# A change to a kernel

A Trainium2 kernel in Tile. Each change is traced through the code before it is run; then its result is given, and at the end why.

## The inputs

From the reference program:

~~~python
D_MODEL = 1024
BATCH = 1
SEQ = 512
DEPTH = 2
N_MIXERS = 4
RMS_EPS = 1e-6
LN_EPS = 1e-5
NEG_INF = -1e30
BIG = 1e9
D_FF = -(-8 * D_MODEL // (3 * 256)) * 256
CONV_WIDTH = 31
NSA_HEAD_DIM = 64
NSA_HEADS = D_MODEL // NSA_HEAD_DIM
NSA_KV_GROUPS = 4
NSA_CMP_BLOCK = 32
NSA_CMP_STRIDE = 16
NSA_SLC_BLOCK = 64
NSA_TOP_N = 16
NSA_LOCAL_BLOCKS = 2
NSA_WINDOW = 512
NSA_Q_CHUNK = 32
NSA_PROJ = NSA_HEADS * NSA_HEAD_DIM + 6 * NSA_KV_GROUPS * NSA_HEAD_DIM + 3 * NSA_HEADS
ROPE_THETA = 500000.0
ROPE_DIMS = NSA_HEAD_DIM // 4
S5_GROUP = 16
S5_STATE = 64
S5_N_GROUPS = D_MODEL // S5_GROUP
POOL_WINDOWS = (2, 4, 8, 16)
POOL_GROUP = D_MODEL // len(POOL_WINDOWS)
kernel_name = 'hybrid_conv_nsa_s5_pool_trunk'
~~~

The reference program's inputs, by name, type and shape:

~~~text
x: float32 [1, 512, 1024]
positions: int32 [512]
norm_mix: float32 [2, 1024]
norm_ffn: float32 [2, 1024]
ffn_w_in: float32 [2, 1024, 5632]
ffn_w_out: float32 [2, 2816, 1024]
conv_w_in: float32 [1, 1024, 2048]
conv_b_in: float32 [1, 2048]
conv_w_dw: float32 [1, 31, 1024]
conv_b_dw: float32 [1, 1024]
conv_ln_g: float32 [1, 1024]
conv_ln_b: float32 [1, 1024]
conv_w_out: float32 [1, 1024, 1024]
nsa_w_in: float32 [1, 1024, 2608]
nsa_q_gain: float32 [1, 64]
nsa_k_gain: float32 [1, 3, 64]
nsa_cmp_pos: float32 [1, 2, 32, 64]
nsa_cmp_w1: float32 [1, 2, 2048, 64]
nsa_cmp_b1: float32 [1, 2, 64]
nsa_cmp_w2: float32 [1, 2, 64, 64]
nsa_w_out: float32 [1, 1024, 1024]
s5_lam_re: float32 [0, 64, 64]
s5_lam_im: float32 [0, 64, 64]
s5_log_step: float32 [0, 64]
s5_b_re: float32 [0, 64, 64, 16]
s5_b_im: float32 [0, 64, 64, 16]
s5_c_re: float32 [0, 64, 16, 64]
s5_c_im: float32 [0, 64, 16, 64]
s5_d: float32 [0, 1024]
s5_w_glu: float32 [0, 1024, 2048]
s5_b_glu: float32 [0, 2048]
pool_w: float32 [0, 4, 256, 256]
pool_scale: float32 [0, 1024]
~~~

## The kernel

This version passes the check below. Parts that the changes do not touch are left out, as marked.

~~~python
import math
from contextlib import ExitStack
import numpy as np
import concourse.bass as bass
import concourse.tile as tile
from concourse import mybir
from concourse._compat import with_exitstack
F32 = mybir.dt.float32
F32R = mybir.dt.float32r
BF16 = mybir.dt.bfloat16
I32 = mybir.dt.int32
AF = mybir.ActivationFunctionType
ALU = mybir.AluOpType
AX = mybir.AxisListType
PSUM = bass.MemoryType.PSUM
P = 128
T = 512
D = 1024
NK = 8
# ... lines 20 to 24 left out
NEG = -1e30
# ... lines 26 to 31 left out
V_QG, V_KG, V_CB = 72, 73, 76
V_INVF, V_SGN, V_ISR, V_NISR = 78, 79, 80, 81
NVEC = 82
C_ID = 0
# ... lines 36 to 43 stand in the diff
NNSA = N_E + 768
DVE_CONV = (0, 1)
PE_CONV = (2, 3, 4, 5, 6, 7)
LN_ORDER = (0, 1)
# ... lines 48 to 53 left out
PH_B = 48
NPH = PH_B + 8 * len(PE_CONV)
# ... lines 56 to 62 left out
BESIDE = {
    2: {"b": "vc w"},
    3: {"b": "w r0 r1"},
    4: {"b": "w r2", 3: "m1 h1"},
    5: {"b": "w i1 f0 r3", 6: "y0 e0"},
# ... lines 68 to 87 stand in the diff
NST = NF - NREG
NB = 7
EARLY = 3
SROWS = tuple(range(3, 11))
# ... lines 92 to 95 left out
ROW_SLOT = {f: ("gah", "gal", "S2", "gbh", "gbl")[i % 5] for i, f in enumerate(RROWS[3:13])}
ROW_AT = {1: (21, 11), **{j: (RROWS[j + 2],) for j in range(2, 11)}}
RAW_AT = {2: 0, 4: 1, 6: 2, 8: 3}
SUM_AT = {3: 0, 5: 1, 7: 2, 9: 3}
FINISHED = 2
TABLES_AT = {8: 0, 9: 1, 10: 2, 11: 3, 12: 4}
# ... lines 102 to 108 stand in the diff
ASIDE = 32
BEFORE_SW = 24
SKEW = 4
def _two_pi_pieces():
    rest, out = 2.0 * math.pi, []
    for _ in range(4):
# ... lines 115 to 117 left out
        out.append(piece)
        rest -= piece
    out.append(float(np.float32(rest)))
    return out
class Ordered:
    def __init__(self, tc, eng, on):
        self.tc, self.eng, self.on = tc, eng, on
    def __getattr__(self, name):
        f = getattr(self.eng, name)
# ... lines 127 to 134 left out
def strands(z, n=T):
    return z.rearrange("p (c a b) -> p c b a", a=2, b=n // 2) if n < z.shape[1] else z.rearrange("p (a b) -> p b a", a=2)
def stored(z, n=T):
    return z.rearrange("p (c a b) -> p c a b", a=2, b=n // 2) if n < z.shape[1] else z.rearrange("p (a b) -> p a b", a=2)
def source(z, n=T):
    return z.rearrange("p (c b a) -> p c a b", a=2, b=n // 2) if n < z.shape[1] else z.rearrange("p (b a) -> p a b", a=2)
@with_exitstack
def trunk(ctx: ExitStack, tc: tile.TileContext, A, out):
    order = [False]
    nc = Engines(tc, order)
    cst = ctx.enter_context(tc.tile_pool(name="cst", bufs=1))
    ctx.enter_context(tc.tile_pool(name="edge", bufs=1, side="right")).tile([P, EDGE], F32, name="edge")
    xp = ctx.enter_context(tc.tile_pool(name="xp", bufs=1))
    wp = ctx.enter_context(tc.tile_pool(name="wp", bufs=3))
    tp = ctx.enter_context(tc.tile_pool(name="tp", bufs=2))
    hx = [ExitStack()]
    hps = [hx[0].enter_context(tc.tile_pool(name="hp", bufs=1, reuse_waits="tile"))]
    cnt = [0]
    def nm(s):
        cnt[0] += 1
        return f"{s}_{cnt[0]}"
# ... lines 156 to 192 left out
    raws, split, los = {}, {}, set()
# ... lines 194 to 205 left out
    def w_dma(i, eng=None):
        if i in raws or i >= len(units):
            return
        ap, cols, _ = units[i]
        t = wp.tile([P, 1024], F32, tag="wr", name=f"wr{i}")
        (eng or nc.sync).dma_start(t[:, :cols], ap)
        raws[i] = t
    def w_hi(i):
# ... lines 214 to 216 left out
        _, cols, c0 = units[i]
        hi = wp.tile([P, 1024], F32R, tag="wh", name=f"wh{i}", bufs=2)[:, c0:]
        lo = wp.tile([P, 1024], F32R, tag="wl", name=f"wl{i}", bufs=2)[:, c0:]
        parted(after(nc.scalar.activation(hi[:, :cols], raws[i][:, :cols], AF.Copy), pin.get(AF)))
        split[i] = (hi, lo)
    def w_lo(i=None):
# ... lines 223 to 226 left out
        hi, lo = split[i]
# ... lines 228 to 251 left out
    cb = cx0.enter_context(tc.tile_pool(name="cb", bufs=1, side="right"))
    ph = cb.tile([P, NPH], F32, name="ph")
# ... lines 254 to 256 left out
    cc = cst.tile([P, NCST], F32, name="cc")
# ... lines 258 to 260 left out
    ident = cc[:, C_ID:C_ID + 128]
# ... lines 262 to 271 left out
        held(nc.tensor.matmul(ps, wh, xh, start=first, stop=False))
        held(nc.tensor.matmul(ps, wh, xl, start=False, stop=False))
        held(nc.tensor.matmul(ps, wl, xh, start=False, stop=last))
# ... lines 275 to 286 left out
    def warm(ps, n, behind=None):
        for _ in range(n):
# ... lines 289 to 296 left out
        held(nc.scalar.activation(put(hh[m]), take(x[m]), AF.Copy, scale=g))
        held(nc.vector.scalar_tensor_tensor(put(hl[m]), take(x[m]), g, put(hh[m]), ALU.mult, ALU.subtract))
    def sum_x(m, acc, eng=None, on_v=False):
# ... lines 300 to 306 left out
    def finish_x(m, gcol, acc, eng=None):
# ... lines 308 to 315 left out
        ps = pool.tile([P, T], F32, tag=tag, name=nm("ssq"))
# ... lines 317 to 359 left out
        ps = pool.tile([P, T], F32, tag=tag, name=nm("pp"))
# ... lines 361 to 369 left out
    def conv_module():
        acc = new_acc()
        with ExitStack() as cx:
            cp = cx.enter_context(tc.tile_pool(name="cp", bufs=1, side="right"))
# ... lines 374 to 399 left out
            def first_w():
                cols = units[0][1]
                state["next"] = 1
                hi, lo = split[0]
# ... lines 404 to 410 left out
            hi, lo = (wp.tile([P, 1024], F32R, tag=t, name=f"{t}0", bufs=2) for t in ("wh", "wl"))
# ... lines 412 to 460 left out
                gr = ct.tile([P, T], F32, tag="A", bufs=3, name=f"gr{i}")
# ... lines 462 to 522 left out
            def conv_ev(i, ps, g0, n):
                ce, nb, _ = sh["g", i]
# ... lines 525 to 538 left out
            def ln_shift(i):
# ... lines 540 to 543 left out
                s2 = cp.tile([P, 8, 64], F32, tag="c", bufs=3, name="s2")[:16]
# ... lines 545 to 552 left out
                q = ct.tile([P, T], F32, tag="A", name=f"lsq{i}", bufs=3)
# ... lines 554 to 557 left out
                    sh["ps"] = pa.tile([P, T], F32, tag="pst", name="lnst", bufs=1)
                for e, z in enumerate((vch[LN_ORDER[n]], q)):
                    r0 = 64 * (n % 2) + 32 * e
                    pe(nc.tensor.matmul(sh["ps"][r0:r0 + 32], onesb[:, :32], z, start=n < 2, stop=n >= NLN - 2))
# ... lines 562 to 680 left out
            po = cx.enter_context(tc.tile_pool(name="po", bufs=6, space=PSUM, reuse_waits="tile"))
# ... lines 682 to 691 left out
                lny[i] = ct.tile([P, T], F32, tag="A", bufs=3, name=f"lny{i}")
# ... lines 693 to 726 left out
    def ffn(acc, gnext, layer, between=None):
        gcol = (V_NF0, V_NF1)[layer]
        H = T // 2
        def pe(ins):
            return ins if order[0] else tc.keep_in_program_order(ins)
        with ExitStack() as cx:
            fp = cx.enter_context(tc.tile_pool(name="fp", bufs=1, side="right", reuse_waits="tile"))
            ft = cx.enter_context(tc.tile_pool(name="ft", bufs=1, side="right", reuse_waits="tile"))
            pm = cx.enter_context(tc.tile_pool(name="fpm", bufs=6, space=PSUM, reuse_waits="tile"))
            pa = cx.enter_context(tc.tile_pool(name="fpa", bufs=2, space=PSUM, reuse_waits="tile"))
# ... lines 737 to 740 left out
            sw = sx.enter_context(tc.tile_pool(name="sw", bufs=1, side="right", reuse_waits="tile"))
# ... lines 742 to 756 left out
            ah, al, ys = {}, {}, {}
# ... lines 758 to 762 left out
            def new_y(f):
                k = f - EARLY - 1
                if f < EARLY or k >= 2 * NK:
                    ys[f] = tp.tile([P, T], F32, tag="sq", name=nm("y"))
                elif k < 0:
                    ys[f] = fp.tile([P, T], F32, tag=f"y{f}", name=nm("y"))
                else:
                    ys[f] = hps[0].tile([P, T], F32, tag=f"h{'hl'[k // NK]}{k % NK}", name=nm("y"))
# ... lines 771 to 786 left out
            def operand_z(c):
# ... lines 788 to 791 left out
                h_, l_ = (ball[:, SKEW + (2 * c + i) * NB * H:SKEW + (2 * c + i + 1) * NB * H] for i in range(2))
# ... lines 793 to 818 left out
            S, S2, raw, part = {}, {}, {}, {}
# ... lines 820 to 825 left out
            def s_pre(n):
                if n < NALL:
                    S[n] = sw.tile([P, 2 * T], F32, tag="S", bufs=3, name=nm("S"))
# ... lines 829 to 836 left out
                    t = S2[n] = sw.tile([P, 2 * T], F32, tag="S2", name=nm("S2"))
                    pe(eng.tensor_tensor(t[:, :T], S[n][:, :T], w[:, :T], ALU.add))
                    pe(eng.tensor_tensor(t[:, T:], t[:, :T], w[:, T:2 * T], ALU.add))
            def s_part(n, key, *of):
                h_ = sw.tile([P, len(of) * T], F32R, tag=key + "h", name=nm("sh"))
                l_ = sw.tile([P, len(of) * T], F32R, tag=key + "l", name=nm("sl"))
# ... lines 843 to 882 left out
            def pair(n, prev):
                q = dict(n=n, a=bank())
                last = n == NST - 1
                w1 = next_w(False)
# ... lines 887 to 899 left out
                c1 = copied(q["a"], "c1")
# ... lines 901 to 937 left out
            def in_turn(*fs):
                def run():
                    for f, *z in fs:
                        f(*z)
# ... lines 942 to 975 left out
            hps[0] = hx[0].enter_context(tc.tile_pool(name="hp", bufs=1, reuse_waits="tile"))
# ... lines 977 to 979 left out
            rh, rw, pss = {}, {}, {}
# ... lines 981 to 990 left out
            def block(c, d, e, neg=False):
                h_, l_, e = stored(bh[c][:, d], H), stored(bl[c][:, d], H), source(e, H)
                if neg:
                    pe(nc.scalar.activation(h_, e, AF.Copy, scale=-1.0))
                    pe(nc.vector.scalar_tensor_tensor(l_, e, -1.0, h_, ALU.mult, ALU.subtract))
                else:
                    pe(nc.scalar.activation(h_, e, AF.Copy))
                    pe(nc.vector.tensor_tensor(l_, e, h_, ALU.subtract))
# ... lines 999 to 1072 left out
            def out_pair(n, prev):
                m0 = 2 * (n - NST)
# ... lines 1075 to 1077 left out
                w1 = next_w(False)
# ... lines 1079 to 1132 left out
    def rope_tables():
# ... lines 1134 to 1155 left out
        def sines():
# ... lines 1157 to 1159 left out
            nc.scalar.activation(cosT, n, AF.Sin, bias=halfpi, scale=-1.0)
        def scaled():
            g.tensor_scalar(sinT, sinT, v(V_SGN), None, ALU.mult)
            g.tensor_scalar(cosT, cosT, v(V_ISR), v(V_NISR), ALU.mult, ALU.add)
        return cosT, sinT, (load, turns, rest, sines, scaled)
    def nsa(acc, cosT, sinT, gnext):
        cx = ExitStack()
# ... lines 1167 to 1180 stand in the diff
            nc.sync.dma_start(z[:, :256], A["cn"][:, N_VM:N_VM + 256])
            ez = [qk.tile([64, T], F32, tag=t, name=nm("cne"), bufs=b) for t, b in (("q2", Q2B), ("sc", 1))]
            for i in range(2):
# ... lines 1184 to 1190 stand in the diff
                nc.gpsimd.memset(e_[64:].bitcast(F32), 0.0)
# ... lines 1192 to 1203 stand in the diff
            return a
        def qk_rs(C, a, n):
            p = C["p"]
            pt = p2.tile([P, 4, n], F32, tag="p2", name=nm("qat"))
            for t in range(4):
                (nc.tensor.matmul(pt[:, t, :], a[:, t * P:(t + 1) * P], C["sel"][:, 64:64 + n], start=True, stop=True))
            y2 = p.tile([P, 4, 2, 32], F32, tag="qy2", name=nm("qy2"))
            nc.gpsimd.memset(y2, 0.0)
            def chain():
                b = p.tile([P, 4 * n], F32, tag="qb", name=nm("qb"))
                nc.vector.scalar_tensor_tensor(b.rearrange("p (t n) -> p t n", t=4),
                                               box["ms"].unsqueeze(2).to_broadcast([P, 4, n]), RMS_EPS, pt,
                                               ALU.mult, ALU.add)
                y = rsqrt(p, b, P, 4 * n, "qr")
                nc.vector.tensor_copy(y2[:, :, :, :n], y.rearrange("p (t n) -> p t n", t=4).unsqueeze(2)
                                      .to_broadcast([P, 4, 2, n]))
# ... lines 1220 to 1239 stand in the diff
        qx = ExitStack()
        qk = pool(qx, "qk", 1, side="right", reuse_waits="tile")
        sx = ExitStack()
        kp = pool(sx, "kp", 1, side="right", reuse_waits="tile")
        w1 = {}
        def load_w1(c):
            t = ap_.tile([P, 2, 8, DH], F32, tag="w1v", name=f"w1_{c}", bufs=2)
            nc.sync.dma_start(t, A["cw1"][c])
            w1[c] = t
        kr = [qk.tile([P, 16, 2, 32], F32, tag="S", name=f"kr{c}", bufs=3) for c in range(2)]
        kb = {}
        C = consts(kp)
        w2 = kp.tile([P, 2, DH], F32, name="w2")
        def loads():
            for c in (1, 0):
                load_w1(c)
                for par in range(2):
                    nc.gpsimd.dma_start(w2[par * 64:par * 64 + 64, c], A["cw2"][c])
        ks, oT = [], []
        box = {}
# ... lines 1260 to 1279 left out
            sqs[e] = (qk.tile([P, T], F32, tag="q2", name=nm("qsq"), bufs=Q2B) if e in (4, 5) else
                      kp.tile([P, T], F32, tag="qsq", name=nm("qsq"), bufs=SQB))
# ... lines 1282 to 1285 left out
        def nsa_hooks():
            def late(m, *sums):
# ... lines 1288 to 1293 left out
            hs = {}
# ... lines 1295 to 1305 left out
        nc.gpsimd.tensor_copy(box["ms"], msq[0])
# ... lines 1307 to 1309 left out
            kb[c] = qk.tile([P, 8, 2, 66], F32, tag="S", name=f"kb{c}", bufs=3)
# ... lines 1311 to 1320 left out
        def behind(f):
            if box.get("steps"):
                later.append(f)
            else:
                f()
        def catch_up(n=9):
            for f in later[:n]:
                f()
            del later[:n]
        def rope_1(e):
            t1s[e] = kp.tile([P, T], F32, tag="t1", name=nm("t1"), bufs=1)
# ... lines 1332 to 1335 left out
        def ssq(ps, cs, sqs, n):
            lead = None
            for c, sq in reversed(list(zip(cs, sqs))):
                g, k = c % 4, c // 4
                z = (nc.tensor.matmul(ps[32 * g:32 * g + 32], C["sel"][:, 32 * k:32 * k + 32], sq, start=k == 0,
# ... lines 1341 to 1365 stand in the diff
                for hf in range(2):
                    for par in range(2):
                        (nc.tensor.matmul(z[par * 64:par * 64 + 64], w1[c][:, hf, q, :], kb[c][:, q, par, hf:hf + 65],
                                            start=q + hf == 0, stop=q + hf == 8))
# ... lines 1370 to 1388 left out
        def cmp_k():
            hid = box["hid", 0][0]
            for a in range(2):
                pk = p2.tile([P, DH], F32, tag="p2", name=nm("pk"))
                for par in range(2):
                    hs = slice(par * 64, par * 64 + 64)
                    nc.tensor.matmul(pk[hs, :32], w2[hs, 0, :], hid[hs, a, :], start=True, stop=True)
                kc = ap_.tile([P, 64], F32, name=f"kcb{a}")
# ... lines 1397 to 1401 left out
        def cmp_v1(a):
            h4 = box["h4", a] = kp.tile([P, 4, 32], F32, tag="h4", name=nm("h4"))
            nc.vector.tensor_copy(h4, box["hid", 1][0][:, a:a + 1, :].to_broadcast([P, 4, 32]))
        def cmp_v2(a):
            pks = box["pk", a] = [p2.tile([P, DH], F32, tag="p2", name=nm("pk")) for _ in range(2)]
            for par in range(2):
                hs = slice(par * 64, par * 64 + 64)
                nc.tensor.matmul(pks[par], box["h4", a][hs].rearrange("p r n -> p (r n)"), w2[hs, 1, :],
                                 start=True, stop=True)
        def cmp_v3(a):
            pks = box["pk", a]
            for jj in range(2):
                vm = kp.tile([P, P], F32, tag="vm", name=nm("vm"))
                for par in range(2):
                    b = jj * 128 + par * 64
                    nc.vector.tensor_tensor(vm[:, par * 64:par * 64 + 64], pks[par], C["z"][:, b:b + 64], ALU.mult)
                vch_ = ap_.tile([P, P], F32R, name=f"vch{a}{jj}")
                vcl_ = ap_.tile([P, P], F32R, name=f"vcl{a}{jj}")
# ... lines 1420 to 1450 stand in the diff
                nc.vector.tensor_reduce(m, s3, AX.X, ALU.max)
                nc.vector.tensor_tensor(s3, s3, m.unsqueeze(2).to_broadcast([P, 16, 32]), ALU.subtract)
                sf = sc.rearrange("p t j n -> p (t j n)")
                behind(lambda: nc.scalar.activation(sf, sf, AF.Exp))
            def soft_c():
                s3 = sc.rearrange("p t j (h n) -> p (t j h) n", h=2)
                l = qk.tile([P, 16], F32, tag="cl", name=nm("cl"), bufs=1)
                nc.vector.tensor_reduce(l, s3, AX.X, ALU.add)
                nc.vector.reciprocal(l, l)
                r0 = 2 * (p % 2)
                gv = gates[:, :, 8 * a:8 * a + 8].rearrange("p t (h r) -> p t r h", h=2)[:, :, r0:r0 + 2, :]
                lv = l.rearrange("p (t j h) -> p t j h", t=4, j=2)
                nc.vector.tensor_tensor(lv, lv, gv, ALU.mult)
# ... lines 1464 to 1482 stand in the diff
                extra[f]()
        def sums(name, cs, n):
            if ("sq", name) not in box:
                box["sq", name] = p2.tile([P, T], F32, tag="O", name=nm("psq"), bufs=1)
# ... lines 1487 to 1504 left out
        for c in range(2):
            extra[f"m{c}"] = lambda c=c: cmp_mlp(c)
            extra[f"h{c}"] = lambda c=c: cmp_hid_a(c)
            extra[f"i{c}"] = lambda c=c: cmp_hid_b(c)
            extra[f"f{c}"] = lambda c=c: cmp_v1(c)
            extra[f"y{c}"] = lambda c=c: cmp_v2(c)
            extra[f"e{c}"] = lambda c=c: cmp_v3(c)
        extra["yc"] = cmp_k
        extra["mv"] = lambda: cmp_move(0)
        extra["sK"] = lambda: (sums("k", range(4), 6), sums("k", (4, 5), 6))
        extra["s6789"] = lambda: sums(0, range(6, 10), 4)
        extra["sABCD"] = lambda: sums(1, range(10, 14), 4)
        for i, (g, n, scale) in enumerate((("k", 12, 1.0), (0, 8, -SCALE), (1, 8, -SCALE))):
            extra[f"a{g}"] = lambda g=g: box.update({("qa", g): qk_sum(C, box["sq", g])})
            extra[f"t{g}"] = lambda g=g, n=n: box.update({("qc", g): qk_rs(C, box["qa", g], n)})
            extra[f"c{g}"] = lambda g=g: box.update({("qr", g): box["qc", g]()})
            extra[f"b{g}"] = lambda g=g, scale=scale: box.update({("qy", g): qk_bc(C, box["qr", g], scale)})
        for e in range(2):
            extra[f"n{e}"] = lambda e=e: (norm_mm(e), norm_x(e))
# ... lines 1524 to 1538 stand in the diff
            if hi:
                w_hi(state["next"] + 1)
            square(e, ps)
        for e in range(2, 14):
            f = BESIDE[e]
            order[0] = True
            if e == 2:
                evacuate(1, pss[1], False)
                w_hi(state["next"] + 1)
                C["split"]()
            else:
                evacuate(e - 1, ps)
            n = state["next"]
            wh, wl = next_w(False)
            ps = px.tile([P, T], F32, tag="px", name=nm("pp"))
            run(f.get("b", ""))
# ... lines 1555 to 1566 left out
        vf = {}
        gates = ap_.tile([P, 4, 48], F32, name="gates")
        def v_mm(wn, pst, k0, n, w, hooks):
            wh, wl = wn
            both = w > 256
            for t in range(4):
                run(hooks[t])
                for k in range(k0, k0 + n):
# ... lines 1575 to 1578 left out
                    for o, (l, r) in enumerate(((hh, wh), (hh, wl), (hl, wh))):
                        nc.tensor.matmul(pst[t], l[k][:, tk], strands(r[:, c], w), start=st and o == 0, stop=sp and o == 2,
                                         skip_group_check=not both)
        def v_evac(hf, pst):
            br = 1 + hf
# ... lines 1584 to 1601 left out
        def sigm_a():
            g2 = gates.rearrange("p a b -> p (a b)")
            nc.vector.tensor_scalar(g2, g2, 80.0, None, ALU.min)
            nc.scalar.activation(g2, g2, AF.Exp)
        def sigm_b():
            g2 = gates.rearrange("p a b -> p (a b)")
            nc.vector.tensor_scalar(g2, g2, 1.0, None, ALU.add)
            nc.vector.reciprocal(g2, g2)
            some = cc[:, C_CMUL:C_CMUL + 128].rearrange("p (t n) -> p t n", t=4)[:, :, :1]
            nc.vector.tensor_tensor(gates[:, :, :16], gates[:, :, :16], some.to_broadcast([P, 4, 16]), ALU.mult)
        extra["ga"] = sigm_a
        extra["gb"] = sigm_b
        pst = [px.tile([P, VW[0]], F32, tag="px", name=nm("pv")) for _ in range(4)]
        gain(13, ps)
        square(13, ps)
# ... lines 1617 to 1708 stand in the diff
            o = ob[j]
            for kc in (2, 3, 1, 0):
# ... lines 1711 to 1718 stand in the diff
            if outs:
                j, o = outs.pop()
                h_ = op.tile([P, T], F32R, tag=f"o{j}", name=nm("oh"))
                l_ = oha.tile([P, T], F32R, name=nm("ol"))
                nc.scalar.activation(stored(h_), source(o), AF.Copy)
                behind(lambda: nc.vector.tensor_tensor(stored(l_), source(o), stored(h_), ALU.subtract))
                oh.append(h_)
                ol.append(l_)
        us = [(j, br) for j in range(8) for br in (1, 2)]
        N = len(us)
        fill_ = list(FILL)
        U = {}
        oh, ol = [], []
        pairs = {}
        def pair_(p, i):
            if i == 0:
# ... lines 1735 to 1741 stand in the diff
            extra[f"w{i}"] = lambda i=i: (w_hi(state["next"] + i), behind(lambda: w_lo(state["next"] + i)))
        extra["cu"] = catch_up
        extra["l"] = weigh_late
        extra["-"] = lambda: None
        def run_fill():
            catch_up()
            if fill_:
                run(fill_.pop(0).replace("+", " "))
# ... lines 1750 to 1822 stand in the diff
            po = pool(cxo, "apo", 8, space=PSUM, **rw)
            acc = new_acc()
            for m in range(NK):
                ps = proj_tile(po, "po", oh, ol)
# ... lines 1827 to 1834 left out
        ox.close()
        sx.close()
        qx.close()
        cx.close()
        return acc
    acc = conv_module()
    cx0.close()
# ... lines 1842 to 1850 left out
    hx[0].close()
def _constants():
    c = np.zeros((P, NCST), np.float32)
# ... lines 1854 to 1860 stand in the diff
        for k in range(6):
            z[32 * (k % 4) + 2 * (k // 4) + i, N_ST + 2 * k + i] = 1.0
            for b in (0, 32):
                z[b + 2 * k + i, N_E + k * 128 + i * 64:N_E + k * 128 + (i + 1) * 64] = 1.0
    n = np.arange(32)
    for t in range(4):
        tok = t * P + p
        ok = (16 * n[None, :] + 31 <= tok[:, None]) & (n[None, :] < NCMP)
        c[:, C_CADD + 64 * t:C_CADD + 64 * t + 64] = np.tile(np.where(ok, 0.0, NEG), (1, 2))
        c[:, C_CMUL + 32 * t:C_CMUL + 32 * t + 32] = ok
    for jj in range(2):
        for par in range(2):
            r0 = jj * 64 + par * 32
            z[r0:r0 + 32, N_VM + jj * 128 + par * 64:N_VM + jj * 128 + par * 64 + 64] = 1.0
    ph = np.zeros((P, NPH), np.float32)
    ph[p, p // 16] = 1.0 / D
# ... lines 1877 to 1880 left out
    return c, z, np.tile(np.eye(16, dtype=np.float32), (8, 1)), ph
# ... lines 1882 to 1884 left out
def _layout(a):
# ... lines 1886 to 1913 left out
    for n, i in enumerate(PE_CONV):
        o["ph"][:, PH_B + 8 * n:PH_B + 8 * n + 8] = np.tile(bdw[i], (8, 1))
# ... lines 1916 to 1921 left out
        for ph in range(8):
# ... lines 1923 to 1992 left out
~~~

## The check

Each version is built for the chip and then run in the instruction-level simulator with its race detector on. The run must end, and the outputs must be finite and agree with the reference within bounds. A version can fail by a data race, a semaphore race, a deadlock, NaN or inf, wrong values, a read of memory that it has not written, or a refusal by the build. The simulator fills memory that was never written with NaN and refuses most reads of bytes that still belong to an earlier tile. Tile gives a tile its slot at its first write; tiles of one tag take their slots in the order in which the code first writes them, while other ready work may be reordered; a deadlock over slots is found when the kernel is built. The race detector takes semaphore waits and drains, with what follows from them, as order. Queue order serves between TensorE's matmuls and transposes, except in the row-tile case below; on another engine it does not order a compute instruction's write after an earlier compute instruction's read, whatever the distance. It also counts as data races, when nothing orders them, two engines on one PSUM bank and 32-partition quadrant, reads included; two matmuls from different row tiles of one tiling mode into one bank and quadrant; and two Pool instructions in which different Q7 cores both read or both write the same 16 partitions, the cores being counted from each operand's start partition. A wait on an engine's compute instruction covers its earlier compute instructions. Most reads of SBUF or PSUM bytes last written under another tensor's name are refused, padding included.

## Change 1, to the kernel above

~~~diff
--- before.py
+++ after.py
@@ -36,8 +36,8 @@
 C_CADD = 128
 C_CMUL = C_CADD + 256
 NCST = C_CMUL + 128
-N_MASK = 0
-N_VM = 128
+N_MK = 0
+N_VM = 512
 N_SEL = N_VM + 256
 N_ST = N_SEL + 64
 N_E = N_ST + 12
@@ -68,20 +68,20 @@
     6: {"b": "w f1 r4", 4: "sK ak", 5: "y1", 6: "e1", 7: "tk"},
     7: {"b": "ck w", 5: "bk r5"},
     8: {2: "n0 n1 mv w r6", 6: "N2 N3"},
-    9: {"b": "x2 x3 d2 w r7", 4: "N4 N5 x4 x5"},
-    10: {"b": "w k2 d4", 2: "m0 h0", 4: "s6789 a0 r8", 7: "t0"},
+    9: {"b": "x2 x3 w r7", 4: "N4 N5 x4 x5"},
+    10: {"b": "w", 2: "m0 h0", 4: "s6789 a0 r8", 7: "t0"},
     11: {"b": "c0 w", 5: "b0 r9 i0"},
     12: {1: "q0 q1 w m0q r10", 5: "yc"},
-    13: {1: "q2 q3 w r11 k4", 5: "p0", 6: "p1"},
+    13: {1: "q2 q3 w r11", 5: "p0", 6: "p1"},
 }
 V_BESIDE = (
-    (("w r12", "st0", "p2m", "sABCD a1"), ("w sa", "t1", "r13 c1", ""), ("w", "", "", "")),
-    (("ga", "w", "s0", "s1 b1"), ("", "s2 s3 w", "gb s4 l", "s5 st1"), ("s6 l", "s7 l", "sc", "")))
+    (("w r12", "", "", "sABCD a1"), ("w sa", "t1", "r13 c1", ""), ("w", "", "", "")),
+    (("ga", "w", "s0", "b1"), ("s1", "w", "gb l", "s2"), ("s3", "l", "sc", "")))
 EVAC_V = ((1, 3), ())
 V_BANK = (2, 3, 0, 1)
-STK_P = (0,)
-FILL = ("tr0 P1.0  P1.1 P1.2  P1.3 P1.4  n4 P1.5+d3  k3+P2.0 n5  P2.1+d5 P2.2  k5 P2.4  n6 P2.5  P2.3 n7  "
-        "P3.0 P3.1  P3.2 P3.3  wd P3.4  P3.5 w0  w1").split()
+FILL = ("tr0 P1.0  P1.1 P1.2  - P1.3  n4 P1.4  P2.0 n5  P2.1 P2.2  - P2.3  n6 P2.4  n7 P3.0  "
+        "P3.1 P3.2  - P3.3  wd P3.4  w0 w1").split()
+HALF = (slice(0, 64), slice(64, P))
 SQB = 4
 Q2B = 4
 NREG = 4
@@ -102,7 +102,6 @@
 ROW_ORDER = {0: (0, 1, 2, 3, 4), NR - 1: (0, 1, 2, 7, 5, 6, 3, 4)}
 OUT_N = 256
 V_ASIDE = 28
-STK_ASIDE = 20
 A_ASIDE = 32
 EDGE = 24
 APART = 16
@@ -1167,14 +1166,8 @@
         def pool(cxx, name, bufs, **kw):
             return cxx.enter_context(tc.tile_pool(name=name, bufs=bufs, **kw))
         ap_ = pool(cx, "ap", 1, side="right", reuse_waits="tile")
-        mask = ap_.tile([P, T], F32, name="mask")
-        nc.gpsimd.memset(mask[:, :384], 0.0)
-        kst, klo, kcb, vcb = {}, {}, [], {}
-        kall = {}
-        def k_tile(kind, a):
-            if (kind, a) not in kall:
-                kall[kind, a] = ap_.tile([P, 2, T], F32R, name=f"{kind}{a}")
-            return kall[kind, a]
+        mk = ap_.tile([P, T], BF16, name="mk")
+        kcb, vcb = [], {}
         rot_n = [0]
         def consts(p):
             z = qk.tile([P, T], F32, tag="q2", name="cn", bufs=Q2B)
@@ -1184,7 +1177,8 @@
                 nc.sync.dma_start(ez[i][:, :384], A["cn"][:64, N_E + 384 * i:N_E + 384 * i + 384])
             sel = p.tile([P, 76], F32, name="sel")
             nc.sync.dma_start(sel, A["cn"][:, N_SEL:N_E])
-            nc.sync.dma_start(mask[:, 384:], A["cn"][:, N_MASK:N_MASK + 128])
+            mf = p.tile([P, T], F32, tag="t1", name="mf", bufs=1)
+            nc.sync.dma_start(mf, A["cn"][:, N_MK:N_MK + T])
             er = [ap_.tile([P, 4, P], F32R, name="er"), p.tile([P, 2, P], F32R, name="ek")]
             er = [er[0][:, c] for c in range(4)] + [er[1][:, c] for c in range(2)]
             for e_ in er:
@@ -1192,12 +1186,15 @@
             def split_c():
                 for c in range(6):
                     nc.scalar.activation(er[c][:64], ez[c // 3][:, c % 3 * 128:c % 3 * 128 + 128], AF.Copy)
+                nc.scalar.activation(mk, mf, AF.Copy)
             rots = []
             for i in range(2):
                 r_ = p.tile([P, T], F32, name=nm("rot"))
                 nc.gpsimd.memset(r_, 0.0)
                 rots.append(r_)
             return dict(z=z, sel=sel, er=er, rots=rots, p=p, split=split_c)
+        def two_banks(name):
+            return pT[0].tile([P, 2, T], F32, tag="T", name=nm(name))
         def qk_sum(C, ps):
             a = C["p"].tile([P, T], F32, tag="qsq", name=nm("qa"), bufs=SQB)
             nc.scalar.activation(a, ps, AF.Copy)
@@ -1220,20 +1217,26 @@
                 return y2
             return chain
         def qk_bc(C, y2, scale=1.0):
-            py = p2.tile([P, T], F32, tag="p2", name=nm("qyt"))
+            late_q = box.get("steps")
+            py = two_banks("qyt")[:, 0] if late_q else p2.tile([P, T], F32, tag="p2", name=nm("qyt"))
             for t in range(4):
                 (nc.tensor.transpose(py[:64, t * P:(t + 1) * P], y2[:, t].rearrange("p a n -> p (a n)"), ident))
             ys = ap_.tile([P, T], F32R, tag="qys", name=nm("qys"), bufs=1)
-            nc.gpsimd.memset(ys[64:].bitcast(F32), 0.0)
+            if not late_q:
+                nc.gpsimd.memset(ys[64:].bitcast(F32), 0.0)
             nc.scalar.activation(stored(ys[:64]), source(py[:64]), AF.Copy, scale=scale)
             nc.vector.scalar_tensor_tensor(stored(ys[32:64]), source(py[32:64]), scale, stored(ys[32:64]), ALU.mult,
                                            ALU.subtract)
             return ys
         def qk_bcast(c, y):
-            bc = p2.tile([P, T], F32, tag="p2", name=nm("bc"))
-            pe(nc.tensor.matmul(bc, C["er"][c], strands(y), start=True, stop=True))
+            if box.get("steps"):
+                bc = two_banks("bc")[:, 0]
+                pe(nc.tensor.matmul(bc, C["er"][c][:64], strands(y[:64]), start=True, stop=True))
+            else:
+                bc = p2.tile([P, T], F32, tag="p2", name=nm("bc"))
+                pe(nc.tensor.matmul(bc, C["er"][c], strands(y), start=True, stop=True))
             return bc
-        ppx, p2x = ExitStack(), ExitStack()
+        ppx, p2x, pT = ExitStack(), ExitStack(), []
         p2 = pool(p2x, "ap2", 3, space=PSUM, reuse_waits="tile")
         px = pool(ppx, "apx", 4, space=PSUM, reuse_waits="tile")
         op = pool(cx, "op", 1, side="right", reuse_waits="tile")
@@ -1341,25 +1344,6 @@
                                         stop=c + 4 >= n))
                 after(z, lead)
                 lead = lead or z
-        def split_1(q, eng, n=None):
-            hi, lo = (qk.tile([P, T], F32R, tag="q2", name=nm(z), bufs=Q2B) for z in ("qh", "ql"))
-            h_, l_, q = (hi, lo, q) if n is None else (stored(hi, n), stored(lo, n), source(q, n))
-            if eng is nc.scalar:
-                eng.activation(h_, q, AF.Copy)
-            else:
-                eng.tensor_copy(h_, q)
-            nc.gpsimd.tensor_tensor(l_, q, h_, ALU.subtract)
-            return hi, lo
-        def k_move(c):
-            box["k2", c] = split_1(ks[c], nc.scalar, P)
-        def k_stack(c):
-            br, a = divmod(c, 2)
-            for par in range(2):
-                hs = slice(par * 64, par * 64 + 64)
-                for z, q in zip(("kh", "kl"), box["k2", c]):
-                    t = k_tile(f"{z}{par}", a)[:, br - 1]
-                    for half in range(2):
-                        nc.sync.dma_start(t[half * 64:half * 64 + 64].bitcast(F32), q[hs].bitcast(F32))
         def cmp_mlp(c):
             z = p2.tile([P, 65], F32, tag="p2", name=nm("z"))
             for q in range(8):
@@ -1420,31 +1404,29 @@
                 nc.scalar.activation(vch_, vm, AF.Copy)
                 nc.vector.tensor_tensor(vcl_, vm, vch_, ALU.subtract)
                 vcb[a, jj] = (vch_, vcl_)
-        qst, pcT = {}, {}
+        pcT = {}
         def pe(ins):
             return ins if order[0] else tc.keep_in_program_order(ins)
         def q_pair(p):
             a = p // 2
             sc = qk.tile([P, 4, 2, 64], F32, tag="sc", name=nm("sc"), bufs=1)
-            def move(jj):
-                box["q2", jj] = split_1(oT[2 * p + jj], nc.gpsimd)
-            def stacks(jj):
-                S2 = qk.tile([P, 1088], F32R, tag="S", name=nm("St"), bufs=3)
-                hi, lo = box["q2", jj]
-                for par in range(2):
-                    hs = slice(par * 64, par * 64 + 64)
-                    S = qst[2 * p + jj, par] = S2[:, STK_ASIDE + par * T:STK_ASIDE + par * T + T]
-                    nc.sync.dma_start(S[hs].bitcast(F32), hi[hs].bitcast(F32))
-                    ls = slice(64 - par * 64, 128 - par * 64)
-                    nc.sync.dma_start(S[ls].bitcast(F32), lo[hs].bitcast(F32))
             def scores(jj):
                 q = oT[2 * p + jj]
-                ps = p2.tile([P, 4, 64], F32, tag="p2", name=nm("psc"))
-                for t in range(4):
-                    pe(nc.tensor.matmul(ps[:, t, :], q[:, t * P:(t + 1) * P], kcb[a], start=True, stop=True))
-                nc.vector.scalar_tensor_tensor(
-                    sc[:, :, jj, :], ps, -1.0,
-                    cc[:, C_CADD:C_CADD + 256].rearrange("p (t n) -> p t n", t=4), ALU.mult, ALU.add)
+                if p == 0:
+                    ps = p2.tile([P, 4, 64], F32, tag="p2", name=nm("psc"))
+                    for t in range(4):
+                        pe(nc.tensor.matmul(ps[:, t, :], q[:, t * P:(t + 1) * P], kcb[a], start=True, stop=True))
+                    ps = ps.rearrange("p t (h n) -> p h t n", h=2)
+                else:
+                    ps = two_banks("psc")
+                    for t in range(4):
+                        for par, hs in enumerate(HALF):
+                            pe(nc.tensor.matmul(ps[:, par, 32 * t:32 * t + 32], q[hs, t * P:(t + 1) * P],
+                                                kcb[a][hs, 32 * par:32 * par + 32], start=True, stop=True))
+                    ps = ps[:, :, :128].rearrange("p h (t n) -> p h t n", t=4)
+                nc.vector.tensor_tensor(sc[:, :, jj, :].rearrange("p t (h n) -> p h t n", h=2),
+                                        cc[:, C_CADD:C_CADD + 256].rearrange("p (t h n) -> p h t n", t=4, h=2), ps,
+                                        ALU.subtract)
             def soft_a():
                 s3 = sc.rearrange("p t j (h n) -> p (t j h) n", h=2)
                 m = qk.tile([P, 16 + APART], F32, tag="cm", name=nm("cm"), bufs=1)[:, :16]
@@ -1464,19 +1446,21 @@
                 nc.gpsimd.tensor_tensor(
                     s3, s3, l.unsqueeze(2).to_broadcast([P, 16, 32]), ALU.mult)
             def trans():
-                pt = p2.tile([P, T], F32, tag="p2", name=nm("pct"))
+                pt = two_banks("pct")
                 for t in range(4):
-                    pe(nc.tensor.transpose(pt[:, t * P:(t + 1) * P], sc[:, t].rearrange("p j n -> p (j n)"), ident))
+                    for h, hs in enumerate(HALF):
+                        pe(nc.tensor.transpose(pt[:, h, 64 * t:64 * t + 64], sc[hs, t].rearrange("p j n -> p (j n)"),
+                                               ident[hs, hs]))
+                pt = pt[:, :, :256].rearrange("p h (t i) -> p h t i", t=4)
                 ph = q3[1].tile([P, T], F32R, tag="pch", name=nm("pch"))
                 pl = q3[1].tile([P, T], F32R, tag="pcl", name=nm("pcl"))
-                nc.scalar.activation(stored(ph), source(pt), AF.Copy)
-                behind(lambda: nc.vector.tensor_tensor(stored(pl), source(pt), stored(ph), ALU.subtract))
+                zh, zl = (z.rearrange("p (t h i) -> p h t i", t=4, h=2) for z in (ph, pl))
+                nc.scalar.activation(zh, pt, AF.Copy)
+                nc.vector.tensor_tensor(zl, pt, zh, ALU.subtract)
                 pcT[p] = (ph, pl)
             if p == 0:
-                return move, scores, stacks, soft_a, soft_c, trans
-            return [lambda: (move(0), scores(0)), lambda: (stacks(0), scores(1)),
-                    soft_a if p < 3 else lambda: (move(1), soft_a()),
-                    lambda: stacks(1), soft_c, trans, lambda: move(1)]
+                return scores, soft_a, soft_c, trans
+            return [lambda: scores(0), lambda: scores(1), soft_a, soft_c, trans]
         extra, bcs = {}, {}
         def run(z):
             for f in z.split():
@@ -1524,15 +1508,11 @@
         for e in range(2, 6):
             extra[f"N{e}"] = lambda e=e: norm_mm(e)
             extra[f"x{e}"] = lambda e=e: norm_x(e)
-            extra[f"d{e}"] = lambda e=e: k_move(e)
-            extra[f"k{e}"] = lambda e=e: k_stack(e)
         for j in range(8):
             extra[(f"q{j}", f"n{j}")[j > 3]] = lambda e=j + 6: (norm_mm(e), norm_x(e))
         def first_pair():
-            move, scores, stacks, soft_a, soft_c, trans = q_pair(0)
-            extra.update(p0=lambda: scores(0), p1=lambda: scores(1), st0=lambda: stacks(0), st1=lambda: stacks(1),
-                         p2m=lambda: move(1), sa=soft_a, sc=soft_c, tr0=trans)
-            move(0)
+            scores, soft_a, soft_c, trans = q_pair(0)
+            extra.update(p0=lambda: scores(0), p1=lambda: scores(1), sa=soft_a, sc=soft_c, tr0=trans)
         extra["m0q"] = first_pair
         def evacuate(e, ps, hi=True):
             gain(e, ps)
@@ -1617,92 +1597,98 @@
         rope_1(13)
         v_half(0, [pst[i] for i in V_BANK], *V_BESIDE[0])
         ppx.close()
+        p2x.close()
         sx.close()
         ax = ExitStack()
         rw = dict(reuse_waits="tile")
         q3 = [pool(sx, "q3r", 2, side="right", **rw)]
-        pS = [pool(ax, "apS", 2, space=PSUM, **rw)]
+        pT.append(pool(ax, "apT", 1, space=PSUM, **rw))
+        pS = pool(ax, "apS", 2, space=PSUM, **rw)
         pvx = ExitStack()
         pv = pool(pvx, "apv", 1, space=PSUM, **rw)
         def offs(t):
             return P * t * (t + 1) // 2
         P0 = ap_.tile([P, 4, P], F32, tag="kr1", name="P0")
-        def begin(j, par, br):
-            ms = qk.tile([P, 8], F32, tag="mx", name=nm("mx"), bufs=8)
-            return dict(j=j, par=par, br=br, mx=ms[:, :4], sm=ms[:, 4:])
+        def begin(j):
+            ms = qk.tile([P, 2, 2, 2, 4], F32, tag="mx", name=nm("mx"), bufs=3)
+            return [dict(j=j, br=br, all=ms[:, 0], mx=ms[:, 0, br - 1], sm=ms[:, 1, br - 1]) for br in (1, 2)]
         def room(U):
-            U["P"] = q3[U["br"] - 1].tile([P, 1280], F32, tag="Pm", name=nm("Pm"), bufs=2)
-        def block(U, t):
+            U["P"] = [q3[U["br"] - 1].tile([P, 1280], F32, tag="Pm", name=nm("Pm"), bufs=2) for _ in range(2)]
+        def block(U, par, t):
             if t == 0 and U["br"] == 2:
-                return P0[:, 2 * (U["j"] % 2) + U["par"]]
-            return U["P"][:, offs(t):offs(t) + P * (t + 1)]
-        n_s = [0]
+                return P0[:, 2 * (U["j"] % 2) + par]
+            return U["P"][par][:, offs(t):offs(t) + P * (t + 1)]
         late = []
         def score(U, t):
-            j, par, br = U["j"], U["par"], U["br"]
+            j, br = U["j"], U["br"]
             w = P * (t + 1)
-            def peak(U, s):
-                nc.vector.tensor_tensor_reduce(block(U, t), s, mask[:, T - w:], 1.0, 3e38, ALU.add, ALU.min,
-                                               U["mx"][:, t:t + 1])
-            def power(U):
-                Pt = block(U, t)
-                nc.scalar.activation(Pt, Pt, AF.Exp, bias=U["mx"][:, t:t + 1], scale=-1.0,
-                                     accum_out=U["sm"][:, t:t + 1])
-                if t % 2 == 0:
-                    late.append((U, t))
-            if t == 0 and br == 2:
-                power(U)
-                return
-            stk = qst[j, par][:, t * P:(t + 1) * P]
-            n_s[0] += 1
-            ps = pS[len(pS) > 1 and n_s[0] % 3 == 2].tile([P, T], F32, tag="S", name=nm("S"))
-            ks = [kall[f"{z}{par}", j // 4] for z in ("kh", "kl")]
-            if t == 0:
-                o, ks = ps[:, :2 * P], [z[:, :, :P].rearrange("p r (a b) -> p r b a", a=2) for z in ks]
-            else:
-                o, ks = ps[:, :w], [strands(z[:, br - 1, :w], P) for z in ks]
-            for i, z in enumerate(ks):
-                pe(nc.tensor.matmul(o, stk, z, start=i == 0, stop=i == 1))
-            peak(U, ps[:, :w])
-            power(U)
-            if t == 0:
-                peak(U["next"], ps[:, P:2 * P])
+            def power(U, c):
+                for par in range(2):
+                    nc.scalar.activation(block(U, par, t), ps[:, par, c:c + w], AF.Exp, bias=U["mx"][:, par, t:t + 1],
+                                         scale=-1.0, accum_out=U["sm"][:, par, t:t + 1])
+            if t or br == 1:
+                ps = pS.tile([P, 2, T], F32, tag="S", name=nm("S"))
+                for i, b in enumerate((br,) if t else (1, 2)):
+                    for par, hs in enumerate(HALF):
+                        pe(nc.tensor.matmul(ps[:, par, i * w:(i + 1) * w], oT[j][hs, t * P:(t + 1) * P],
+                                            ks[2 * b + j // 4][hs, :w], start=i == 0, stop=False, skip_group_check=True))
+                n = 1 if t else 2
+                for k in range(2):
+                    for par, hs in enumerate(HALF):
+                        m = mk[hs, 256 + k * P:256 + k * P + P]
+                        pe(nc.tensor.matmul(ps[:, par, w - P:w - P + n * P].rearrange("p (b k) -> p b k", b=n),
+                                            mk[hs, k * P:k * P + P], m.unsqueeze(1).to_broadcast([64, n, P]),
+                                            start=False, stop=k == 1, skip_group_check=True))
+                if t:
+                    nc.vector.tensor_reduce(U["mx"][:, :, t], ps[:, :, :w], AX.X, ALU.min)
+                    power(U, 0)
+                else:
+                    nc.vector.tensor_reduce(U["all"][:, :, :, 0].rearrange("p b h -> p h b"),
+                                            ps[:, :, :2 * P].rearrange("p h (b k) -> p h b k", b=2), AX.X, ALU.min)
+                    power(U, 0)
+                    power(U["next"], P)
+            if t % 2 == 0:
+                late.append((U, t))
         def weigh_late():
             if late:
                 weigh(*late.pop(0))
         def weigh(U, t):
-            j, par, br = U["j"], U["par"], U["br"]
+            j, br = U["j"], U["br"]
             a, r = divmod(j, 4)
-            h = 4 * (2 * a + par) + r
-            sm = U["sm"][:, t:t + 2]
+            sm = U["sm"][:, :, t:t + 2]
             nc.vector.reciprocal(sm, sm)
             for k in (1, 0):
-                Pt = block(U, t + k)
-                nc.gpsimd.tensor_scalar(Pt, Pt, sm[:, k:k + 1], gates[:, t + k, br * 16 + h:br * 16 + h + 1],
-                                        ALU.mult, ALU.mult)
-        def flip(parts, tag, eng):
-            pt = p2.tile([P, T], F32, tag="p2", name=nm("T"))
-            t_ = box["q4"].tile([P, T], F32, tag=tag, name=nm("t"), bufs=2 if tag != "t2" else 1)
-            c = 0
-            for u, kc in parts:
-                n = T - P * kc
-                u[kc] = t_[:, c:c + n]
-                for t in range(kc, 4):
-                    pe(nc.tensor.transpose(pt[:, c:c + P], block(u, t)[:, P * kc:P * kc + P], ident))
-                    c += P
-            if eng is nc.vector:
-                eng.tensor_copy(t_, pt)
-            else:
-                eng.activation(t_, pt, AF.Copy)
+                for par in range(2):
+                    Pt = block(U, par, t + k)
+                    c = br * 16 + 4 * (2 * a + par) + r
+                    nc.gpsimd.tensor_scalar(Pt, Pt, sm[:, par, k:k + 1], gates[:, t + k, c:c + 1], ALU.mult, ALU.mult)
+        def flip(U, ts, eng):
+            if "T" not in U:
+                U["T"] = box["q4"].tile([P, 8, 4, 2, 64], F32, tag="t", name=nm("t"))
+            pt = two_banks("T")
+            b = 0
+            for t in ts:
+                n = 2 * (t + 1)
+                for i in range(n):
+                    kc, par = divmod(i, 2)
+                    for h, hs in enumerate(HALF):
+                        pe(nc.tensor.transpose(pt[:, h, 64 * (b + i):64 * (b + i) + 64],
+                                               block(U, par, t)[hs, P * kc:P * kc + P], ident[hs, hs]))
+                o = U["T"][:, :n, t].rearrange("p b h i -> p h b i")
+                z = pt[:, :, 64 * b:64 * (b + n)].rearrange("p h (b i) -> p h b i", i=64)
+                if eng is nc.vector:
+                    eng.tensor_copy(o, z)
+                else:
+                    eng.activation(o, z, AF.Copy)
+                b += n
         ob, outs = {}, []
-        def values(Us):
-            j, br = Us[0]["j"], Us[0]["br"]
+        def values(U):
+            j, br = U["j"], U["br"]
             a = j // 4
             if br == 1:
-                ob[j] = (p2, pO)[j % 2].tile([P, T], F32, tag="O", name=nm("O"), bufs=1)
+                ob[j] = pO.tile([P, T], F32, tag="O", name=nm("O"))
                 ph, pl = pcT[j // 2]
                 ch, cl = vcb[a, j % 2]
-                ph, pl = strands(ph), strands(pl)
                 pe(nc.tensor.matmul(ob[j], ch, ph, start=True, stop=False))
                 pe(nc.tensor.matmul(ob[j], ch, pl, start=False, stop=False))
                 pe(nc.tensor.matmul(ob[j], cl, ph, start=False, stop=False))
@@ -1711,8 +1697,8 @@
                 last = br == 2 and kc == 0
                 for par in range(2):
                     g = slice((2 * a + par) * DH, (2 * a + par + 1) * DH)
-                    pe(nc.tensor.matmul(o[par * 64:par * 64 + 64, P * kc:], vf[br][:, kc, g], Us[par][kc], start=False,
-                                        stop=last))
+                    z = U["T"][:, 2 * kc + par, kc:].rearrange("p t h i -> p (t h i)")
+                    pe(nc.tensor.matmul(o[par * 64:par * 64 + 64, P * kc:], vf[br][:, kc, g], z, start=False, stop=last))
                 if last:
                     outs.append((j, o))
         def out_parts():
@@ -1735,7 +1721,7 @@
                 pairs[p] = q_pair(p)
             pairs[p][i]()
         for p in range(1, 4):
-            for i in range(7):
+            for i in range(5):
                 extra[f"P{p}.{i}"] = lambda p=p, i=i: pair_(p, i)
         extra["wd"] = lambda: [w_dma(state["next"] + i) for i in range(3)]
         for i in range(2):
@@ -1750,73 +1736,50 @@
         def start(n):
             j, br = us[n]
             if br == 1:
-                U[n], U[n + 1] = ([begin(j, par, b) for par in range(2)] for b in (1, 2))
-                for u, z in zip(U[n], U[n + 1]):
-                    u["next"] = z
-            for u in U[n]:
-                room(u)
+                U[n], U[n + 1] = begin(j)
+                U[n]["next"] = U[n + 1]
+            room(U[n])
         start(0)
-        for i, (par, t) in enumerate((par, t) for par in range(2) for t in (3, 2, 1, 0)):
-            extra[f"s{i}"] = lambda par=par, t=t: box.update(S=score(U[0][par], t))
+        for i, t in enumerate((3, 2, 1, 0)):
+            extra[f"s{i}"] = lambda t=t: score(U[0], t)
         box["steps"] = True
         pvs = [pv.tile([P, T], F32, name=nm("pv")) for _ in range(2)]
         v_half(1, [pvs[t // 2][:, t % 2 * 256:t % 2 * 256 + 256] for t in range(4)], *V_BESIDE[1])
         pvx.close()
         hx[0].close()
-        pS.append(pool(ax, "apS2", 1, space=PSUM, **rw))
-        pO = pool(ax, "apO", 1, space=PSUM, **rw)
+        pO = pool(ax, "apO", 2, space=PSUM, **rw)
         ox = ExitStack()
         pool(ox, "aside", 1, side="right").tile([P, APART], F32, name="aside")
         oha = pool(ox, "oha", 1, side="right", **rw)
         q3.append(pool(ax, "q3", 2, **rw))
         box["q4"] = pool(ax, "q4", 2, **rw)
         for n in range(1, N + 2):
-            S = n < N
-            F = n <= N
-            if S:
+            def sc_(t):
+                if n < N:
+                    score(U[n], t)
+            def flip_(ts, eng):
+                if n <= N:
+                    flip(U[n - 1], ts, eng)
+            if n < N:
                 start(n)
-            def sc_(par, *ts):
-                if S:
-                    for t in ts:
-                        score(U[n][par], t)
+            flip_((3,), nc.vector)
+            sc_(3)
+            weigh_late()
+            sc_(2)
+            catch_up()
             if n > 1:
-                weigh_late()
-            if n in (3, 7):
-                run(f"P{n // 4 + 1}.6")
-            sc_(0, 3, 2, 1)
-            if n == 1:
-                weigh_late()
-            if n > 1:
-                catch_up()
                 values(U.pop(n - 2))
-            sc_(0, 0)
-            if F:
-                ua, ub = U[n - 1]
-                flip(((ua, 2), (ub, 2)), "t2", nc.vector if n == 1 else nc.scalar)
+            flip_((2,), nc.vector)
+            weigh_late()
+            sc_(1)
             run_fill()
-            if F:
-                flip(((ua, 1), (ua, 3)), "t1", nc.vector)
-            weigh_late()
-            sc_(1, 3)
-            if F:
-                flip(((ub, 1), (ub, 3)), "t1", nc.vector)
-            weigh_late()
-            if n == 1:
-                catch_up(1)
-            sc_(1, 2, 1, 0)
-            weigh_late()
-            if n != 4:
-                run_fill()
-            if F:
-                flip(((ua, 0),), "t0", nc.vector if n == N - 1 else nc.scalar)
-                flip(((ub, 0),), "t0", nc.scalar)
-            if n == 4:
-                run_fill()
+            flip_((1, 0), nc.scalar)
+            sc_(0)
             out_parts()
+            run_fill()
         catch_up()
         order[0] = False
         ax.close()
-        p2x.close()
         hx[0] = ExitStack()
         hps[0] = pool(hx[0], "hp2", 1, reuse_waits="tile")
         with ExitStack() as cxo:
@@ -1854,7 +1817,11 @@
     z = np.zeros((P, NNSA), np.float32)
     p = np.arange(P)
     c[:, C_ID:C_ID + 128] = np.eye(P)
-    z[:, N_MASK:N_MASK + 128] = np.where(p[None, :] > p[:, None], -NEG, 0.0)
+    h = np.arange(64)
+    for k in range(2):
+        for i in range(2):
+            z[64 * i + h, N_MK + P * k + 64 * k + h] = 1.0
+            z[64 * i:64 * i + 64, N_MK + 256 + P * k:N_MK + 384 + P * k] = np.where(p[None, :] > 64 * k + h[:, None], -NEG, 0.0)
     for i in range(2):
         for k in range(2):
             z[i * 64:(i + 1) * 64, N_SEL + k * 32 + 2 * k + i] = 1.0 / DH
~~~

### Trace

1. The diff, in order.
- `N_MK`/`N_VM`: the mask constant in `cn` widens to 512 columns.
- `BESIDE`, `V_BESIDE`, `FILL`: the stack and split steps go, and `b1` moves to after `s0`.
- `mk` (BF16) replaces `mask`, loaded through `mf` (kp, tag "t1").
- `two_banks` is a 4 KiB `apT` tile with one slot.
- `qk_bc` and `qk_bcast` get a late form on 64 rows.
- `split_1`, `k_move`, `k_stack` and the stacks go.
- `scores`, `trans` and `flip` work by 64-row halves.
- `score` handles both heads at once, with the mask added on TensorE.
- `p2x` closes early, `pS` becomes 2 slots of 2 banks, `pO` 2 slots.
- The main loop and the host constants are rewritten.

2. Mask constant. The identity stands at row 64i+h, column 128k+64k+h: columns 0..63 for k=0 and 192..255 for k=1. The slice `mk[hs, k*P:k*P+P]` therefore selects tokens 0..63, then 64..127. The right side, at 256+128k, is 1e30 where key > 64k+h. The product is 1e30 above the diagonal and otherwise 0, all finite in BF16. `N_VM = 512` starts where the mask ends.

3. Does `mf` disturb tag "t1", `bufs=1`? It is written in `consts` and read by `split_c` at e == 2. `rope_1` first runs after that, with the same [P,T] F32 shape. The order is sound.

4. PSUM banks. After `ppx.close()` and `p2x.close()` eight are free: apT 2, apS 2x2=4, apv 2. After `pvx.close()`, pO takes 2. The total is 8 both times.

5. Does anything still call `p2` after its close? In the printed code, `tr0` uses `two_banks`. `b1` runs in `v_half(1)`, after `box["steps"] = True`, so it uses `two_banks`; `n4`..`n7` come later too. `t1`, `sABCD`, `p0`, `p1`, `yc` all precede the close. `ob[j]` uses `pO`. No printed late user remains.

6. Row tiles. Rows 0..63 and 64..127 form two row tiles, which must not share a bank and quadrant; the Trainium skill's PSUM page says different row tiles may not access one bank at the same time. In `score` the half `hs` always goes to `ps[:, par]`, and `par` is a whole bank of 512 fp32. The mask matmuls keep that pairing. `trans` and `flip` send `sc[hs]` and `block(...)[hs]` to `pt[:, h]`. `scores` for p>0 uses `ps[:, par]`. Each bank sees one row tile per tile lifetime, and reuse waits for the evacuation, which waits for the matmuls.

7. Accumulation bits. At t=0, i=0 writes columns 0..127 with `start=True`; i=1 writes 128..255 without it into cleared bits and overwrites. Masks then add over 0..255. At t=3 one start covers 0..511 and masks add at 384..511. Columns 0..383 see no stop, but the PSUM page says `last_mm` has no effect, and `skip_group_check=True` is given. `trans` restarts per block, but nothing accumulates there.

8. Score arithmetic. Old stacks multiplied rows `hs` of q with rows `hs` of k, index `2*br + a`; `ks[2 * b + j // 4]` is the same. With q scaled by -SCALE, `min` then exp(-s+min) matches the old form. For t: `mx[:, :, t]` is [P,2] from [P,2,w]. For t=0: `all[:,:,:,0]` is [P,b,h], rearranged to h,b, from [P,h,b,128]. `power(U["next"], P)` writes P0, which `block` returns without needing `room`.

9. Do `ks` tiles survive `sx.close()`? Their allocation is in left-out lines. The old `d3` and `d5` read `ks[3]` and `ks[5]` in FILL, after that close, so the kind lives that long there; for 2 and 4 the line is unseen.

10. `qk_bc` late: rows 64.. of `ys` are unwritten. Reads are `strands(y[:64])` against `er[c][:64]`, so none touches them.

11. Weighing order. `s1` queues (0,2), `gb l` weighs it after the gates are ready; `s3` queues (0,0), the next `l` weighs it. In trip n, t=2 is queued then weighed after `flip_((2,))`; t=0 is queued last and weighed in trip n+1 before `flip_((1, 0))`. At n=16, (15,0) is still weighed. `values(U.pop(n - 2))` ends with 15 at n=17. Each flip of 3 or 2 comes a trip after its weighing.

12. FILL, two per trip: `tr0` n=1; `P1.4` n=4, needed at n=6; `P2.4` n=8, needed at 10; `P3.4` n=12, needed at 14. `n4` is at n=4, before `P2.0` (n=5) and score j=4 (n=8); `n7` (n=9) precedes `P3.1` (n=10). The deferred Exp of `P1.2` (n=2) runs in `catch_up` at n=3, before `P1.3`.

13. `flip` coverage: t=3 writes 8 blocks (512 columns), t=2 writes 6, (1,0) write 4+2. `values` reads block 2kc+par only for t>=kc, all written. T grows to 16 KiB x 2, against 8 removed `kall` tiles of 4 KiB. A total cannot be formed.

14. Deadlock on the single `apT` slot? `order[0]` is True here, so engines appear held to program order. In `trans`, `flip` and `qk_bc` the readers follow at once; the `behind` in `trans` is gone. For `bc` the reader is in unseen `norm_x`. If it were deferred, DVE would reach it after the t=0 reduce, which waits on PE behind `flip_((1, 0))`, which waits for the slot: a cycle. No printed line shows such a deferral.

15. Does `s0`, which now writes both P tiles before `b1`, cycle with kp's `y2`? ACT waits for PE's transposes of `y2`, and those need nothing from the Exp. No cycle.

16. Weighing: every printed access closes. The riskiest new one is two row tiles writing paired banks, closed by `ps[:, par, ...]` with `enumerate(HALF)`. What remains is the slot of `bc` and the lifetime of `ks` in unseen lines. A pass is forecast, with deadlock as the next candidate.

Verdict before the run: it passes the check (chance of passing: 69 in 100).

### Result

The version passed the check. It also gave the right result on a Trainium2 chip.

## Why change 1 passed

A near version deadlocked:

~~~text
DeadlockException: Deadlock detected!
Tile wr95_9118 (needed by I-9119, InstDMACopy from kernel.py::210) is waiting for a slot of tag 'wr' of pool 'wp' (bufs=3); all of that tag's slots are held by wr92_7042, wr93_7104, wr94_7174.
Tile T_752_7730 (needed by I-7731, InstMatmult from kernel.py::127) is waiting for a slot of tag 'T' of pool 'apT' (bufs=1); all of that tag's slots are held by pct_746_7715.
If the tiles on a line above must be live at the same time, raise bufs= for their tag or give some of them another tag.
  line 1955, in kernel: with tile.TileContext(nc, schedule_with_timeline_sim=True) as tc:
~~~

From that version to this one:

~~~diff
--- before.py
+++ after.py
@@ -1457,5 +1457,5 @@
                 zh, zl = (z.rearrange("p (t h i) -> p h t i", t=4, h=2) for z in (ph, pl))
                 nc.scalar.activation(zh, pt, AF.Copy)
-                behind(lambda: nc.vector.tensor_tensor(zl, pt, zh, ALU.subtract))
+                nc.vector.tensor_tensor(zl, pt, zh, ALU.subtract)
                 pcT[p] = (ph, pl)
             if p == 0:
~~~

The fragile place is the single slot of `two_banks`: pool `apT`, tag "T", one buffer. In `trans`, `pt` has two readers, the ACT copy to `zh` and the subtraction into `zl`. Here the subtraction is issued at once, `nc.vector.tensor_tensor(zl, pt, zh, ALU.subtract)`, so on VectorE it stands ahead of any later operation that needs the next "T" tile.

The near version wrapped this line in `behind`. With `box["steps"]` set it goes to `later`, and `catch_up` runs it. `P1.4` is run by the second `run_fill` of trip 4. Trip 5 opens with `flip_((3,), nc.vector)`, whose transposes need the slot and whose copies run on VectorE, before that trip's `catch_up`. The copy waits for the transposes, these wait for the slot, and the slot waits for the subtraction behind the copy. The rule is from the code and the message: with one slot and program order held, the last reader must precede later work on its own engine that depends on the tag's next tile.

The message says `T_752_7730` waits while `pct_746_7715` holds "T". `pch`, `pcl`, two `Pm` and one `t` are the five names that fit between 746 and 752, so an odd-trip opening after `P1.4`, `P2.4` or `P3.4` is likely; which one is not named. The `wr` line is likely a consequence.

The trace in hindsight. Step 14 decided it: it named the single `apT` slot, program order, and "the `behind` in `trans` is gone", which is exactly the near version's one differing line. It did not follow where that deferral would bite. `tr0` alone would not: in trip 1 branch 2 skips the reduce at t=0, so VectorE reaches `catch_up` freely. Steps 9 and 14 left `ks` and `norm_x` on left-out lines; the pass settles that neither breaks this version in the check, and the chip gave the right result.

To carry over. When a PSUM tile moves to a tag with one slot, list every reader of that tile and check that none is deferred past an operation on the same engine that depends on the tag's next tile.
